# A change to a kernel

A Trainium2 kernel in raw Bass. Each change is traced through the code before it is run; then its result is given, and at the end why.

## The inputs

From the reference program:

~~~python
D_MODEL = 1024
BATCH = 1
SEQ = 512
DEPTH = 1
CHUNK = 64
N_LEFT_CHUNKS = 8
BAND = (N_LEFT_CHUNKS + 1) * CHUNK
HEAD_DIM = 64
N_HEADS_A = 8
N_HEADS_B = 8
WIDTH_A = N_HEADS_A * HEAD_DIM
WIDTH_B = N_HEADS_B * HEAD_DIM
POOL_WINDOWS = (2, 4, 8, 16)
N_POOL_GROUPS = len(POOL_WINDOWS)
POOL_GROUP_DIM = D_MODEL // 8
WIDTH_C = N_POOL_GROUPS * POOL_GROUP_DIM
N_BRANCHES = 3
MAX_REL_DIST = 2 * CHUNK
REL_TABLE = MAX_REL_DIST + CHUNK
D_FF = 2816
CONV_WIDTH = 3
Q_BLOCK = 128
EPS = 1e-6
IN_SIZES = (WIDTH_A, WIDTH_A, WIDTH_A, WIDTH_B, WIDTH_B, WIDTH_B, WIDTH_C,
            N_BRANCHES * D_MODEL)
IN_COLS = sum(IN_SIZES)
IN_SPLITS = [int(v) for v in np.cumsum(IN_SIZES)[:-1]]
kernel_name = "hybrid_chunk_causal_gated_branches"
_drawn_inputs = setup_inputs
def setup_inputs(seed: int = 0) -> dict:
    key = jax.random.key(seed)
    ks = jax.random.split(key, 20)
    f32 = jnp.float32
    n = lambda k, shape, s: jax.random.normal(k, shape, f32) * s
    L = DEPTH
    return {
        "x": n(ks[0], (BATCH, SEQ, D_MODEL), 1.0),
        "norm_mix": 1.0 + n(ks[1], (L, D_MODEL), 0.05),
        "w_in": n(ks[2], (L, D_MODEL, IN_COLS), D_MODEL ** -0.5),
        "b_gate": n(ks[3], (L, N_BRANCHES * D_MODEL), 0.1),
        "q_norm_a": 1.0 + n(ks[4], (L, HEAD_DIM), 0.05),
        "k_norm_a": 1.0 + n(ks[5], (L, HEAD_DIM), 0.05),
        "rel_bias_a": n(ks[6], (L, N_HEADS_A, REL_TABLE), 0.5),
        "w_pool": n(ks[7], (L, N_POOL_GROUPS, POOL_GROUP_DIM, POOL_GROUP_DIM), POOL_GROUP_DIM ** -0.5),
        "pool_scale": 1.0 + n(ks[8], (L, WIDTH_C), 0.1),
        "w_branch_a": n(ks[9], (L, WIDTH_A, D_MODEL), WIDTH_A ** -0.5),
        "w_branch_b": n(ks[10], (L, WIDTH_B, D_MODEL), WIDTH_B ** -0.5),
        "w_branch_c": n(ks[11], (L, WIDTH_C, D_MODEL), WIDTH_C ** -0.5),
        "w_out": n(ks[12], (L, D_MODEL, D_MODEL), D_MODEL ** -0.5),
        "norm_ffn": 1.0 + n(ks[13], (L, D_MODEL), 0.05),
        "w_up": n(ks[14], (L, D_MODEL, 2 * D_FF), D_MODEL ** -0.5),
        "conv_w": n(ks[15], (L, CONV_WIDTH, 2 * D_FF), CONV_WIDTH ** -0.5),
        "conv_b": n(ks[16], (L, 2 * D_FF), 0.02),
        "w_down": n(ks[17], (L, D_FF, D_MODEL), D_FF ** -0.5),
    }
def setup_inputs(seed=0):
    import zlib
    import numpy as np
    out = dict(_drawn_inputs(seed))
    spreads = {}
    factors = {'q_norm_a': 8.0, 'k_norm_a': 8.0, 'conv_b': 4.229}
    for name, (base, spread) in spreads.items():
        noise = np.random.default_rng([zlib.crc32(name.encode()), seed]).standard_normal(out[name].shape)
        drawn = base * np.exp(spread * noise) if base else spread * noise
        out[name] = __import__('jax').numpy.asarray(drawn.astype(out[name].dtype))
    for name, factor in factors.items():
        out[name] = (out[name] * factor).astype(out[name].dtype)
    return out
~~~

## The kernel

This version passes the check below. Parts that the changes do not touch are left out, as marked.

~~~python
import concourse.bass as bass
from concourse import mybir
from contextlib import ExitStack
FP32 = mybir.dt.float32
F32R = mybir.dt.float32r
ACT = mybir.ActivationFunctionType
ALU = mybir.AluOpType
P = 128
S = 512
TT = S // P
D = 1024
KD = D // P
HD = 64
# ... lines 14 to 17 left out
KF = FF // P
EPS = 1e-6
REL = 192
REL_ROW = 640
MASKED = -1e30
# ... lines 23 to 29 left out
N_SLOT = 10
# ... lines 31 to 38 left out
PROJ = (0, 1)
HEAD = (5, 2)
# ... lines 41 to 46 stand in the diff
    ctx = ExitStack()
    with ctx:
        def sb(name, shape, dt=FP32):
            return ctx.enter_context(nc.sbuf_tensor(name, shape, dt))
        def sem(name):
            return ctx.enter_context(nc.semaphore(name))
        def region(kb, *specs):
            with ExitStack() as scope:
                if kb:
                    scope.enter_context(nc.sbuf_tensor(f"below_{specs[0][0]}", [P, 256 * kb], FP32))
                return [scope.enter_context(nc.sbuf_tensor(n, s, d)) for n, s, d in specs]
        w_raw = sb("w_raw", [P, 2, UNIT])
        w_hi = sb("w_hi", [P, 2, UNIT], F32R)
        w_lo = sb("w_lo", [P, 2, UNIT], F32R)
# ... lines 61 to 67 stand in the diff
        rows = sb("rows", [P, 2, P])
        par = sb("par", [P, 2, P])
        eps = sb("eps", [P, 1])
        tok = sb("tok", [P, 6, TT])
        hstat = sb("hstat", [P, 2, 3, TT])
        qk_gain = sb("qk_gain", [P, 2])
        masked = sb("masked", [P, 2, HD])
        ident_b = sb("ident_b", [P, P], mybir.dt.bfloat16)
        causal_b = sb("causal_b", [P, P], mybir.dt.bfloat16)
        inv = sb("inv", [P, 3, 16])
        sb("line_pad", [P, 8])
        CW0, CW1, BG, GM, GF = (0, 0), (0, 44), (0, 88), (0, 112), (0, 120)
        CW2, CB, PSC, GQ, GK = (1, 0), (1, 44), (1, 88), (1, 92), (1, 93)
        def pcol(where, i):
            t, c = where
            return par[:, t, c + i:c + i + 1] if isinstance(i, int) else par[:, t, bass.ds(i + c, 1)]
        x_scaled, squares = region(0, ("x_scaled", [P, TT, D], FP32), ("squares", [P, TT, D], FP32))
        x_in, = region(64, ("x_in", [P, TT, D], FP32))
# ... lines 86 to 92 stand in the diff
            ("pt_hi", [P, SCORES], F32R), ("pt_lo", [P, SCORES], F32R),
# ... lines 94 to 100 stand in the diff
        keep = (keep0, keep1)
        u_pad, = region(64, ("u_pad", [P, 4, 16 + S], FP32))
        win, = region(73, ("win", [P, 2, 16 + S], FP32))
        pl_hi, = region(80, ("pl_hi", [P, 2, S], F32R))
        wp_hi, wp_lo, wp_raw = region(89, ("wp_hi", [P, 4, P], F32R), ("wp_lo", [P, 4, P], F32R),
                                      ("wp_raw", [P, 4, P], FP32))
        pl_lo, pl = region(96, ("pl_lo", [P, 2, S], F32R), ("pl", [P, S], FP32))
        x_re, m_hi, m_lo, oc_hi, oc_lo = region(
            64, ("x_re", [P, TT, D], FP32), ("m_hi", [P, KD, S], F32R), ("m_lo", [P, KD, S], F32R),
# ... lines 110 to 119 left out
        ps = ctx.enter_context(nc.psum_tensor("ps", [P, 8, S], FP32))
# ... lines 121 to 132 left out
                                                              sem("tok_step"), sem("rstd_ready"))
        xs_ready, xs_used, h_hi_ready, h_lo_ready = sem("xs_ready"), sem("xs_used"), sem("h_hi_ready"), sem("h_lo_ready")
# ... lines 135 to 146 stand in the diff
        keep_done, beta_done, scan_done = sem("keep_done"), sem("beta_done"), sem("scan_done")
        suffix_init = sem("suffix_init")
        t_done, pt_hi_ready, pt_lo_ready = sem("t_done"), sem("pt_hi_ready"), sem("pt_lo_ready")
        v_hi_ready, v_lo_ready = sem("v_hi_ready"), sem("v_lo_ready")
        pv_done, o_part_ready, o_sum_ready, o_hi_ready, o_lo_ready = (sem("pv_done"), sem("o_part_ready"), sem("o_sum_ready"), sem("o_hi_ready"),
                                                        sem("o_lo_ready"))
# ... lines 153 to 156 left out
        win_ready = sem("win_ready")
# ... lines 158 to 173 left out
        def r32(ap):
            return ap.bitcast(FP32)
        def own(h):
            return slice(HD * h, HD * h + HD)
# ... lines 178 to 191 left out
        def _(sp):
# ... lines 193 to 215 left out
            for src, (t, c) in ((q_norm_a, GQ), (k_norm_a, GK)):
                for i in range(2):
                    sp.dma_start(rows[c:c + 1, t, i * HD:(i + 1) * HD], src[:, :]).then_inc(rows_landed, 16)
# ... lines 219 to 263 left out
        def _(pool):
# ... lines 265 to 281 left out
            pool.tensor_tensor(w_lo[:, 1, :], w_raw[:, 1, :], r32(w_hi[:, 1, :]), ALU.subtract).then_inc(lo_ready, 1)
# ... lines 283 to 285 left out
            windows = bass.AP(frow_dram.tensor, 0, [[REL_ROW, 8], [1, P], [1, S]])
            def bias_load(hh, h):
                if not (isinstance(hh, int) and hh < 2):
                    pool.wait_ge(negmax_ready, hh * 4 - 4)
                pool.dma_start(bias_rev[:, h, :], windows[hh, :, :]).then_inc(bias_landed, 16)
                pool.wait_ge(bias_landed, hh * 16 + 16)
                pool.tensor_tensor(bias_rev[0:HD, h, 0:HD], masked[0:HD, 0, :], masked[0:HD, 1, :], ALU.add)\
# ... lines 293 to 319 stand in the diff
                w = WINDOWS[g]
                pool.wait_ge(u_stored, i + 1)
# ... lines 322 to 324 left out
                while width < w:
                    lo = 2 * width - 1
                    dst = win[:, n % 2, :]
                    ins = pool.tensor_tensor(dst[:, lo:16 + S], src[:, lo:16 + S],
                                             src[:, lo - width:16 + S - width], ALU.add)
                    src, width, n = dst, 2 * width, n + 1
                    if width < w:
                        step += 1
# ... lines 333 to 341 stand in the diff
                    pool.wait_ge(sg_ready, j + 1)
                    pool.tensor_tensor(sg[:, i, :], sg[:, i, :], conv_out[:, 2 * i, :], ALU.mult).then_inc(silu_ready, 1)
                    pool.wait_ge(silu_ready, j + 1)
                    pool.wait_ge(conv_done, j * 2 + 2)
                    pool.tensor_tensor(act_sb[:, j, :],
                                       sg[:, i, :], conv_out[:, 2 * i + 1, :], ALU.mult).then_inc(act_ready, 1)
        @block.scalar
        def _(act_e):
            a = act_e
            act = nc.scalar.activation
            def hi(n, slot):
                a.wait_ge(w_landed[slot], ((n // 2 + 1) * 32) if isinstance(n, int) else 0)
                if not (isinstance(n, int) and n < 2):
                    a.wait_ge(unit_done, n - 1)
                act(w_hi[:, slot, :], w_raw[:, slot, :], ACT.Copy).then_inc(hi_ready, 1)
            def hi_at(n, slot, half):
                a.wait_ge(w_landed[slot], half * 32 + 32)
                a.wait_ge(unit_done, n - 1)
                act(w_hi[:, slot, :], w_raw[:, slot, :], ACT.Copy).then_inc(hi_ready, 1)
            a.preload_act_table_set("natural_log_exp_and_others")
            a.wait_ge(const_ready, 1)
            for t in range(TT):
                a.wait_ge(x_landed[t], 16)
                act(squares[:, t, :], x_in[:, t, :], ACT.Square, accum_out=tok[:, 0, t:t + 1]).then_inc(ssq_done, 1)
                a.wait_ge(ssq_done, t + 1)
                act(tok[:, 2, t:t + 1], tok[:, 0, t:t + 1], ACT.Ln, scale=1.0 / D, bias=eps[:, :]).then_inc(ln_done, 1)
                a.wait_ge(ln_done, t + 1)
                act(tok[:, 3, t:t + 1], tok[:, 2, t:t + 1], ACT.Exp, scale=-0.5).then_inc(exp0_done, 1)
# ... lines 370 to 372 left out
            for k in range(KD):
                a.wait_ge(xs_used, k + 1)
                act(h_hi[:, k, :], ps[:, k, :], ACT.Copy, scale=g_mix[:, k:k + 1]).then_inc(h_hi_ready, 1)
            def after(n):
                hi(n + 2, n % 2)
            def proj_a(t, i, bank, used, prev):
# ... lines 379 to 397 stand in the diff
            proj_a(0, 0, 0, N_QK0 + 1, False)
            after(N_QK0)
# ... lines 400 to 406 stand in the diff
            after(N_VA + 2)
            after(N_VA + 3)
            act(v_a[:, :, :], ps[:, V_A_BANKS[0]:V_A_BANKS[0] + 4, :], ACT.Copy).then_inc(v_stored, 1)
# ... lines 410 to 412 left out
            act(v_b[:, 2:4, :], ps[:, V_B_BANKS[2]:V_B_BANKS[2] + 2, :], ACT.Copy).then_inc(v_stored, 1)
# ... lines 414 to 416 left out
            def attn_probs(s, h, branch):
# ... lines 418 to 423 left out
                else:
# ... lines 425 to 427 left out
                    act(keep[h][:, :], flat, ACT.Sigmoid, scale=-0.125).then_inc(keep_done, 1)
                    act(pa[h][:, 0:SCORES], flat, ACT.Sigmoid, scale=0.125).then_inc(beta_done, 1)
            def v_split_hi(s, v, pair):
                if not (isinstance(s, int) and s == 0):
                    a.wait_ge(pv_done, s * 2)
                for h in range(2):
                    last = act(v_st[:, h, :, own(h)], v[:, :, bass.ds(pair * P + h * HD, HD)], ACT.Copy)
                last.then_inc(v_hi_ready, 1)
            def pt_split_hi(s, h, first):
# ... lines 437 to 439 left out
                flat = ps[:, HEAD[h]:HEAD[h] + 3, :].rearrange("p b c -> p (b c)")[:, 0:SCORES]
                act(pt_hi[:, :], flat, ACT.Copy).then_inc(pt_hi_ready, 1)
# ... lines 442 to 452 stand in the diff
                act(dst, ps[:, bank, :], ACT.Identity, bias=pcol(BG, g)).then_inc(gate_stored, 1)
            def slot_a(s, proj):
                b = s * 4 + N_SLOT
                half = s * 2 + N_SLOT // 2
                first = s == 0
                t = s * 2 + 2
                attn_probs(s, 0, "A")
                attn_probs(s, 1, "A")
                pt_split_hi(s, 0, first)
                if proj == "A":
                    proj_a(t, 0, PROJ[0], b + 1, True)
                else:
                    a.wait_ge(unit_done, b + 1)
                    act(qk_hi[:, 0, :], ps[:, PROJ[0], :], ACT.Copy).then_inc(qk_hi_ready, 1)
# ... lines 467 to 494 stand in the diff
                attn_probs(s, 0, "B")
                attn_probs(s, 1, "B")
                a.wait_ge(unit_done, b + 1)
                act(qk_hi[:, 0, :], ps[:, PROJ[0], :], ACT.Copy).then_inc(qk_hi_ready, 1)
                hi_at(b + 2, 0, half + 1)
                pt_split_hi(s, 0, False)
                a.wait_ge(unit_done, b + 2)
                act(qk_hi[:, 1, :], ps[:, PROJ[1], :], ACT.Copy).then_inc(qk_hi_ready, 1)
# ... lines 503 to 516 stand in the diff
            slot_a(3, "B")
            a.preload_act_table(ACT.Sigmoid)
            with a.Fori(4, 7) as s:
                slot_b(s)
            s, b = 7, N_SLOT + 28
            half = b // 2
            attn_probs(s, 0, "B")
            attn_probs(s, 1, "B")
            def u_store(i, bank):
# ... lines 526 to 528 left out
                act(u_pad[:, GROUPS[i], 16:16 + S], ps[:, bank, :], ACT.Copy).then_inc(u_stored, 1)
            u_store(0, PROJ[0])
            hi_at(b + 2, 0, half + 1)
            pt_split_hi(s, 0, False)
            u_store(1, PROJ[1])
# ... lines 534 to 540 stand in the diff
                a.wait_ge(pl_ready, i + 1)
                if i >= 2:
                    a.wait_ge(mix_done, i - 1)
                act(pl_hi[:, i % 2, :], pl[:, :], ACT.Copy).then_inc(pl_hi_ready, 1)
            def oc_split_hi(i):
                a.wait_ge(mix_done, i + 1)
                g = GROUPS[i]
                act(oc_hi[:, g, :], ps[:, MIX + i, :], ACT.Copy, scale=pcol(PSC, g)).then_inc(oc_hi_ready, 1)
            hi_at(b + 4, 0, half + 2)
# ... lines 550 to 556 stand in the diff
            gate_store(14, PROJ[0], b + 5)
            hi(b + 6, 0)
# ... lines 559 to 567 left out
            with a.Fori(0, KD // 2) as mm:
                for i in range(2):
# ... lines 570 to 579 left out
                    act(mg[:, 3, :], ps[:, 4 * i + 2, :], ACT.Sigmoid, bias=pcol(BG, m + 2 * KD)).then_inc(sig_c, 1)
                    hi_at(n + 4, i, h3 + ((N_MERGE + 3 * i + 4) // 2))
                    a.wait_ge(mg_ready, m + 1)
                    act(m_hi[:, m, :], mg[:, 0, :], ACT.Copy).then_inc(m_hi_ready, 1)
            a.preload_act_table_set("natural_log_exp_and_others")
            def x1_square(t):
                a.wait_ge(x1_ready, t + 1)
                act(sq_x1[:, :], x1[:, t, :], ACT.Square, accum_out=tok[:, 0, t:t + 1]).then_inc(x1_ssq, 1)
# ... lines 588 to 594 left out
            for k in range(KD):
                a.wait_ge(x1_t_done, k + 1)
                act(h_hi[:, k, :], ps[:, k, :], ACT.Copy, scale=pcol(GF, k)).then_inc(h2_hi, 1)
            x1_square(2)
            x1_square(3)
            act(tok[:, 2, :], tok[:, 0, :], ACT.Ln, scale=1.0 / D, bias=eps[:, :]).then_inc(x1_ln, 1)
            a.wait_ge(x1_ln, 1)
            act(tok[:, 3, :], tok[:, 2, :], ACT.Exp, scale=-0.5).then_inc(x1_exp, 1)
# ... lines 603 to 605 left out
            act(r_ffn[:, :], ps[:, 4, :], ACT.Copy).then_inc(r_ready, 1)
            def up(jj, first):
                for i in range(2):
                    j = jj * 2 + i
                    n = jj * 4 + (N_UP + 2 * i)
                    for gv in range(2):
# ... lines 612 to 617 left out
                        act(conv_out[:, e, :], conv_in[:, e, 2:2 + S], ACT.Identity, scale=pcol(CW2, j + KF * gv),
                            bias=pcol(CB, j + KF * gv)).then_inc(tap_init, 1)
                    a.wait_ge(conv_done, jj * 4 + (2 * i + 1))
                    act(sg[:, i, :], conv_out[:, 2 * i, :], ACT.Sigmoid).then_inc(sg_ready, 1)
            def a_split(k, slot, first):
# ... lines 623 to 625 left out
                act(a_hi[:, slot, :], act_sb[:, k, :], ACT.Copy).then_inc(a_hi_ready, 1)
# ... lines 627 to 632 left out
            with a.Fori(0, KF // 2 - 1) as kk:
                for i in range(2):
                    hi_at(kk * 2 + (N_DOWN + i + 2), i, kk + (N_DOWN // 2 + 1))
                    a_split(kk * 2 + (i + 2), i, False)
        @block.vector
        def _(d):
            v = nc.vector
            def lo(n, slot):
# ... lines 641 to 650 stand in the diff
                ms, r, c = tok[:, 1, t:t + 1], tok[:, 3, t:t + 1], tok[:, 4, t:t + 1]
                d.wait_ge(ssq_done, t + 1)
                v.tensor_scalar(ms, tok[:, 0, t:t + 1], 1.0 / D, EPS, ALU.mult, ALU.add).then_inc(tok_step, 1)
                d.wait_ge(exp0_done, t + 1)
                d.wait_ge(tok_step, 2 * t + 1)
                v.scalar_tensor_tensor(out=c, in0=r, scalar=ms, in1=r, op0=ALU.mult, op1=ALU.mult).then_inc(tok_step, 1)
                d.wait_ge(tok_step, 2 * t + 2)
                v.tensor_scalar(c, c, -0.5, 1.5, ALU.mult, ALU.add).then_inc(rstd_ready, 1)
                d.wait_ge(rstd_ready, t + 1)
                v.tensor_scalar(x_scaled[:, t, :], x_in[:, t, :], r, c, ALU.mult, ALU.mult).then_inc(xs_ready, 1)
            lo(N_QK0, 0)
            d.wait_ge(gmix_ready, 1)
            for k in range(KD):
                d.wait_ge(h_hi_ready, k + 1)
                v.scalar_tensor_tensor(out=h_lo[:, k, :], in0=ps[:, k, :], scalar=g_mix[:, k:k + 1],
                                       in1=r32(h_hi[:, k, :]), op0=ALU.mult, op1=ALU.subtract).then_inc(h_lo_ready, 1)
            d.wait_ge(rel_landed, 16)
            v.tensor_scalar(frow[:, 0, 64:64 + REL], frow[:, 1, 0:REL], 8.0, None, ALU.mult).then_inc(frow_ready, 1)
            d.wait_ge(frow_ready, 1)
# ... lines 670 to 690 stand in the diff
                d.wait_ge(qk_hi_ready, t + 1)
                v.tensor_tensor(qk_lo[:, i, :], qk_raw[:, i, :], r32(qk_hi[:, i, :]), ALU.subtract)\
                    .then_inc(qk_lo_ready, 1)
            d.wait_ge(lo_ready, N_VA)
            lo(N_VA, 0)
# ... lines 696 to 706 stand in the diff
            hat_lo(0, 0)
            hat_lo(1, 1)
            for u in range(5):
                lo(N_VB + u, u % 2)
            d.wait_ge(v_b_half, 1)
            v.tensor_copy(v_b[:, 0:2, :], ps[:, V_B_BANKS[0]:V_B_BANKS[0] + 2, :]).then_inc(v_b_stored, 1)
            lo(N_VB + 5, 1)
            def scores_of(h, c, n):
                return ps[:, HEAD[h]:HEAD[h] + 3, :].rearrange("p b c -> p (b c)")[:, c:c + n]
            def softmax_logits(s, h):
                for qt, c, n in segs():
                    v.tensor_tensor_reduce(out=pa[h][:, c:c + n], in0=scores_of(h, c, n), in1=bias_rev[:, h, n - 1::-1],
                                           scale=-0.125, scalar=-MASKED, op0=ALU.add, op1=ALU.min,
# ... lines 720 to 747 left out
            def v_split_lo(s, vv, pair):
                d.wait_ge(v_hi_ready, s + 1)
                for h in range(2):
                    last = v.tensor_tensor(v_st[:, h, :, own(1 - h)], vv[:, :, bass.ds(pair * P + h * HD, HD)],
                                           r32(v_st[:, h, :, own(h)]), ALU.subtract)
                last.then_inc(v_lo_ready, 1)
            def pt_split_lo(s, h):
                d.wait_ge(pt_hi_ready, s * 2 + h + 1)
# ... lines 756 to 763 stand in the diff
                    .then_inc(qk_lo_ready, 1)
            def slot_a(s, proj):
# ... lines 766 to 773 left out
                softmax_logits(s, 1)
                softmax_scale(s, 1)
# ... lines 776 to 790 stand in the diff
                    hat_lo(t + 1, 1)
                o_sum_up(s, 1)
                lo(b + 4, 0)
                if proj == "A":
                    v_split_lo(s + 1, v_a, s + 1)
                else:
                    v_split_lo(s + 1, v_b, s - 3)
                lo(b + 5, 1)
            def slot_b(s):
                b = s * 4 + N_SLOT
                t = s * 2 + 2
                stick_scan(s, 0)
                stick_weights(s, 0)
# ... lines 804 to 809 stand in the diff
                lo(b + 3, 1)
                o_sum_up(s, 0)
                pt_split_lo(s, 1)
                lo(b + 4, 0)
                o_sum_up(s, 1)
                v_split_lo(s + 1, v_b, s - 3)
                lo(b + 5, 1)
            v_split_lo(0, v_a, 0)
# ... lines 818 to 826 left out
            with d.Fori(4, 7) as s:
# ... lines 828 to 831 left out
            stick_scan(s, 0)
# ... lines 833 to 838 stand in the diff
            o_sum_up(s, 0)
            pt_split_lo(s, 1)
            v.memset(inv[:, 0, :], 1.0).then_inc(inv_step, 1)
            d.wait_ge(inv_step, 1)
            v.tensor_tensor_scan(inv[:, 1, :], inv[:, 0, :], inv[:, 0, :], 0.0, ALU.add, ALU.bypass).then_inc(inv_step, 1)
# ... lines 844 to 846 left out
            v.tensor_tensor(wp_lo[:, :, :], wp_raw[:, :, :], r32(wp_hi[:, :, :]), ALU.subtract).then_inc(wp_lo_ready, 1)
            d.wait_ge(inv_step, 3)
            def pooled(i):
                g = GROUPS[i]
                w = WINDOWS[g]
                d.wait_ge(win_ready, i + 1)
# ... lines 853 to 855 left out
                v.scalar_tensor_tensor(out=pl[:, :], in0=sums[:, 16:], scalar=1.0 / w, in1=u_pad[:, g, 16:],
                                       op0=ALU.mult, op1=ALU.subtract).then_inc(pl_step, 1)
                d.wait_ge(pl_step, 2 * i + 1)
                v.tensor_tensor(pl[:, 0:w - 1], sums[:, 16:15 + w], inv[:, 2, 0:w - 1], ALU.mult).then_inc(pl_step, 1)
# ... lines 860 to 862 left out
            def pooled_lo(i):
                d.wait_ge(pl_hi_ready, i + 1)
                v.tensor_tensor(pl_lo[:, i % 2, :], pl[:, :], r32(pl_hi[:, i % 2, :]), ALU.subtract)\
                    .then_inc(pl_lo_ready, 1)
            def oc_split_lo(i):
                g = GROUPS[i]
                d.wait_ge(oc_hi_ready, i + 1)
                v.scalar_tensor_tensor(out=oc_lo[:, g, :], in0=ps[:, MIX + i, :], scalar=pcol(PSC, g),
                                       in1=r32(oc_hi[:, g, :]), op0=ALU.mult, op1=ALU.subtract).then_inc(oc_lo_ready, 1)
            pooled(0)
            lo(b + 4, 0)
# ... lines 874 to 879 stand in the diff
            lo(b + 6, 0)
# ... lines 881 to 885 left out
            lo(b + 7, 1)
            oc_split_lo(2)
            oc_split_lo(3)
            def merge(mm, i, first):
                m = mm * 2 + i
                n = mm * 6 + (N_MERGE + 3 * i)
                bank = 4 * i
# ... lines 893 to 899 left out
                v.tensor_tensor(mg[:, 1, :], ps[:, bank + 1, :], gm[1], ALU.mult).then_inc(mg_step, 1)
                d.wait_ge(mg_step, m * 3 + 1)
                v.tensor_tensor(mg[:, 0, :], mg[:, 0, :], mg[:, 1, :], ALU.add).then_inc(mg_step, 1)
# ... lines 903 to 905 left out
                v.tensor_tensor(mg[:, 2, :], ps[:, bank + 3, :], mg[:, 3, :], ALU.mult).then_inc(mg_step, 1)
                d.wait_ge(mg_step, m * 3 + 3)
                v.tensor_tensor(mg[:, 0, :], mg[:, 0, :], mg[:, 2, :], ALU.add).then_inc(mg_ready, 1)
# ... lines 909 to 911 left out
                v.tensor_tensor(m_lo[:, at, :], mg[:, 0, :], r32(m_hi[:, at, :]), ALU.subtract).then_inc(m_lo_ready, 1)
# ... lines 913 to 921 left out
            for t in range(TT):
# ... lines 923 to 926 left out
                v.tensor_tensor(x1[:, t, :].rearrange("p (h c) -> p h c", h=2), ps[:, 2 * t:2 * t + 2, :],
                                x_re[:, t, :].rearrange("p (h c) -> p h c", h=2), ALU.add).then_inc(x1_ready, 1)
            lo(N_UP + 1, 1)
            for k in range(KD):
                d.wait_ge(h2_hi, k + 1)
                v.scalar_tensor_tensor(out=h_lo[:, k, :], in0=ps[:, k, :], scalar=pcol(GF, k), in1=r32(h_hi[:, k, :]),
                                       op0=ALU.mult, op1=ALU.subtract).then_inc(h2_lo, 1)
            ms, r, c, r1 = (tok[:, i, :] for i in (1, 3, 4, 5))
            d.wait_ge(x1_ssq, TT)
            v.tensor_scalar(ms, tok[:, 0, :], -0.5 / D, -0.5 * EPS, ALU.mult, ALU.add).then_inc(ffn_step, 1)
            d.wait_ge(x1_exp, 1)
            d.wait_ge(ffn_step, 1)
            v.tensor_tensor(c, r, r, ALU.mult).then_inc(ffn_step, 1)
            d.wait_ge(ffn_step, 2)
            v.tensor_tensor(c, c, ms, ALU.mult).then_inc(ffn_step, 1)
            d.wait_ge(ffn_step, 3)
            v.scalar_tensor_tensor(out=r1, in0=c, scalar=1.5, in1=r, op0=ALU.add, op1=ALU.mult).then_inc(ffn_step, 1)
# ... lines 944 to 956 left out
            def taps(jj, i, gv):
# ... lines 958 to 960 left out
                v.scalar_tensor_tensor(out=conv_out[:, e, :], in0=conv_in[:, e, 1:1 + S], scalar=pcol(CW1, j + KF * gv),
                                       in1=conv_out[:, e, :], op0=ALU.mult, op1=ALU.add).then_inc(tap1_done, 1)
                d.wait_ge(tap1_done, count)
                v.scalar_tensor_tensor(out=conv_out[:, e, :], in0=conv_in[:, e, 0:S], scalar=pcol(CW0, j + KF * gv),
                                       in1=conv_out[:, e, :], op0=ALU.mult, op1=ALU.add).then_inc(conv_done, 1)
            def conv_input(jj, i, gv):
                n, e = jj * 4 + (N_UP + 2 * i), 2 * i + gv
                d.wait_ge(unit_done, n + gv + 1)
                v.tensor_tensor(conv_in[:, e, 2:2 + S], ps[:, e, :], r_ffn[:, :], ALU.mult).then_inc(cin_ready, 1)
# ... lines 970 to 986 left out
            def a_split(k, slot):
                d.wait_ge(a_hi_ready, k + 1)
                src = act_sb[:, k, :]
                v.tensor_tensor(a_lo[:, slot, :], src, r32(a_hi[:, slot, :]), ALU.subtract).then_inc(a_lo_ready, 1)
# ... lines 991 to 1006 left out
        def _(pe):
            mm3 = nc.tensor.matmul
# ... lines 1009 to 1039 left out
            def values(n0, banks, u):
                pe.wait_ge(lo_ready, n0 + u + 1)
                for kk in range(2):
                    k = 2 * u + kk
                    for t in range(TT):
# ... lines 1045 to 1047 left out
                                       w_lo[:, u % 2, c], k == 0, k == KD - 1)
                        if n0 == N_VB and k == KD - 1 and t == 1:
# ... lines 1050 to 1064 stand in the diff
                flat = [ps[:, HEAD[h]:HEAD[h] + 3, :].rearrange("p b c -> p (b c)") for h in range(2)]
                masks = attn == "B"
                if masks:
                    for qt in (3, 2, 1, 0):
                        c = S_OFF[qt] + qt * P
                        for h in range(2):
                            mm3(flat[h][:, c:c + P], ident_b[:, :], causal_b[:, :], start=qt != 0, stop=False,
# ... lines 1072 to 1099 left out
            def slot_begin(s, attn):
# ... lines 1101 to 1104 left out
                else:
                    pe.wait_ge(o_sum_ready, s * 2)
# ... lines 1107 to 1111 left out
            def slot_a(s, proj):
                b = s * 4 + N_SLOT
                t = s * 2 + 2
                slot_begin(s, "A")
                tile_of(b, 0, PROJ[0])
                transposes(s, 0)
                if not (isinstance(s, int) and s == 0):
                    pe.wait_ge(gate_stored, s * 2)
# ... lines 1120 to 1133 stand in the diff
                b = s * 4 + N_SLOT
                slot_begin(s, "B")
# ... lines 1136 to 1138 left out
                if proj == "B":
# ... lines 1140 to 1167 left out
            pe.wait_ge(o_sum_ready, 16)
# ... lines 1169 to 1174 left out
            def merge(mm, i, first):
                m = mm * 2 + i
                n = mm * 6 + (N_MERGE + 3 * i)
                bank = 4 * i
                sl = (i, 1 - i, i)
                pe.wait_ge(lo_ready, n + 1)
                if not first:
# ... lines 1182 to 1188 stand in the diff
                        last = product(ps[:, bank + br, :], w_hi[:, sl[0], c], w_lo[:, sl[0], c],
                                       o_hi[:, KB * br + k, :], o_lo[:, KB * br + k, :], k == 0, k == KB - 1)
                last.then_inc(unit_done, 1)
                if first and i == 0:
                    pe.wait_ge(o_sum_ready, 16)
                tile_of(n + 1, sl[1], bank + 2)
# ... lines 1195 to 1241 left out
            def spread_r():
                pe.wait_ge(diag_ready, 1)
                mm3(ps[:, 4, :], ones_all[:, :], r_lo[:, :, :], start=True, stop=False)
                mm3(ps[:, 4, :], ones_all[:, :], r_hi[:, :, :], start=False, stop=True).then_inc(r_in_psum, 1)
# ... lines 1246 to 1298 left out
~~~

## The check

Each version is built for the chip and then run in the instruction-level simulator with its race detector on. The run must end, and the outputs must be finite and agree with the reference within bounds. A version can fail by a data race, a semaphore race, a deadlock, NaN or inf, wrong values, a read of memory that it has not written, or a refusal by the build. The simulator fills memory that was never written with NaN and refuses most reads of bytes that still belong to an earlier tile.

## Change 1, to the kernel above

~~~diff
--- before.py
+++ after.py
@@ -41,6 +41,7 @@
 V_A_BANKS = (2, 3, 4, 5)
 V_B_BANKS = (6, 7, 0, 1)
 PAR_BANK = 6
+SS_BANK = 6
 MIX = 4
 def build(nc, x, norm_mix, w_in, b_gate, q_norm_a, k_norm_a, rel_bias_a, w_pool, pool_scale,
           w_branch_a, w_branch_b, w_branch_c, w_out, norm_ffn, w_up, conv_w, conv_b, w_down, out):
@@ -61,7 +62,7 @@
         h_hi = sb("h_hi", [P, KD, S], F32R)
         h_lo = sb("h_lo", [P, KD, S], F32R)
         ident = sb("ident", [P, P])
-        ones_heads = sb("ones_heads", [P, P])
+        ones_heads = sb("ones_heads", [P, P], F32R)
         ones_all = sb("ones_all", [P, P], F32R)
         g_row = sb("g_row", [KD, P])
         g_mix = sb("g_mix", [P, KD])
@@ -86,7 +87,7 @@
         frow, = region(32, ("frow", [8, 2, REL_ROW], FP32))
         o_hi, o_lo, gates = region(0, ("o_hi", [P, 2 * KB, S], F32R), ("o_lo", [P, 2 * KB, S], F32R),
                                    ("gates", [P, 2 * KD, S], FP32))
-        (v_a, v_b, bias_rev, pa1, qk_hi, qk_lo, pt_hi, pt_lo, v_st, pa0, qk_raw, sq, rn, nt, o_sum) = region(
+        (v_a, v_b, bias_rev, pa1, qk_hi, qk_lo, pt_hi, pt_lo, v_st, pa0, qk_raw, sq, rn, nt, o_other, o_sum) = region(
             64, ("v_a", [P, TT, WB], FP32), ("v_b", [P, TT, WB], FP32), ("bias_rev", [P, 2, S], FP32),
             ("pa1", [P, 3 * P * 8], FP32),
             ("qk_hi", [P, 2, S], F32R), ("qk_lo", [P, 2, S], F32R),
@@ -94,7 +95,7 @@
             ("v_st", [P, 2, TT, P], F32R),
             ("pa0", [P, SCORES], FP32),
             ("qk_raw", [P, 2, S], FP32), ("sq", [P, 2, S], FP32), ("rn", [P, 2, S], FP32), ("nt", [P, 2, S], FP32),
-            ("o_sum", [P, 2, S], FP32))
+            ("o_other", [P, S], FP32), ("o_sum", [P, S], FP32))
         pa = (pa0, pa1)
         keep0, keep1, suffix = region(64 + 59, ("keep0", [P, SCORES], FP32), ("keep1", [P, SCORES], FP32),
                                     ("suffix", [P, SCORES + TT], FP32))
@@ -135,12 +136,11 @@
         frow_step, frow_ready, bias_ready = sem("frow_step"), sem("frow_ready"), sem("bias_ready")
         v_b_half = sem("v_b_half")
         v_stored, v_b_stored = sem("v_stored"), sem("v_b_stored")
-        proj_raw, proj_sq = sem("proj_raw"), sem("proj_sq")
-        ss_done, ms_done, lnq_done, expq_done, newton_step, rn_ready = (
-            sem("ss_done"), sem("ms_done"), sem("lnq_done"), sem("expq_done"), sem("newton_step"), sem("rn_ready"))
-        newton_q = sem("newton_q")
+        proj_raw, proj_sq, sq_lo_ready = sem("proj_raw"), sem("proj_sq"), sem("sq_lo_ready")
+        ss_done, lnq_done, expq_done, newton_step = (sem("ss_done"), sem("lnq_done"), sem("expq_done"),
+                                                     sem("newton_step"))
         heads_step = sem("heads_step")
-        refined, gain_ready = sem("refined"), sem("gain_ready")
+        gain_ready = sem("gain_ready")
         hat_ready, qk_hi_ready, qk_lo_ready = sem("hat_ready"), sem("qk_hi_ready"), sem("qk_lo_ready")
         s_done, negmax_ready, exp_done, recip_done, p_ready = (
             sem("s_done"), sem("negmax_ready"), sem("exp_done"), sem("recip_done"), sem("p_ready"))
@@ -293,27 +293,9 @@
                     .then_inc(bias_ready, 1)
             bias_load(0, 0)
             bias_load(1, 1)
-            def newton_k(pair):
-                pool.wait_ge(expq_done, pair * 2 + 2)
-                pool.tensor_tensor(nt[:, 1, :], rn[:, 1, :], rn[:, 1, :], ALU.mult).then_inc(newton_step, 1)
-                pool.wait_ge(newton_step, pair + 1)
-                pool.tensor_tensor(nt[:, 1, :], nt[:, 1, :], sq[:, 1, :], ALU.mult).then_inc(rn_ready, 1)
-            def o_split_lo(s, h):
-                pool.wait_ge(o_hi_ready, s * 2 + h + 1)
-                pool.tensor_tensor(o_lo[own(h), s, :], o_sum[own(h), h, :], r32(o_hi[own(h), s, :]), ALU.subtract)\
-                    .then_inc(o_lo_ready, 1)
-                pool.wait_ge(o_lo_ready, s * 2 + h + 1)
-            newton_k(0)
             with pool.Fori(0, 3) as s:
                 bias_load(s * 2 + 2, 0)
                 bias_load(s * 2 + 3, 1)
-                newton_k(s + 1)
-                pool.wait_ge(rn_ready, s + 2)
-                o_split_lo(s, 0)
-                o_split_lo(s, 1)
-            with pool.Fori(3, 7) as s:
-                o_split_lo(s, 0)
-                o_split_lo(s, 1)
             pool.wait_ge(p_ready, 16)
             step = 0
             for i, g in enumerate(GROUPS):
@@ -333,9 +315,6 @@
                         ins.then_inc(win_step, 1)
                         pool.wait_ge(win_step, step)
                 ins.then_inc(win_ready, 1)
-                if i < 2:
-                    pool.wait_ge(win_ready, i + 1)
-                    o_split_lo(7, i)
             with pool.Fori(0, KF // 2) as jj:
                 for i in range(2):
                     j = jj * 2 + i
@@ -379,19 +358,14 @@
                 a.wait_ge(unit_done, used)
                 if prev:
                     a.wait_ge(qk_lo_ready, t - 1)
+                act(qk_hi[:, i, :], ps[:, bank, :], ACT.Square)
+                act(sq[:, i, :], ps[:, bank, :], ACT.Square).then_inc(proj_sq, 1)
                 act(qk_raw[:, i, :], ps[:, bank, :], ACT.Copy).then_inc(proj_raw, 1)
-                act(sq[:, i, :], ps[:, bank, :], ACT.Square).then_inc(proj_sq, 1)
-            def norms_a(t, bank):
-                for i in range(2):
-                    a.wait_ge(ss_done, t + (i + 1))
-                    act(sq[:, i, :], ps[:, bank + i, :], ACT.Identity, scale=1.0 / HD, bias=eps[:, :])\
-                        .then_inc(ms_done, 1)
-                for i in range(2):
-                    a.wait_ge(ms_done, t + (i + 1))
-                    act(rn[:, i, :], sq[:, i, :], ACT.Ln).then_inc(lnq_done, 1)
-                for i in range(2):
-                    a.wait_ge(lnq_done, t + (i + 1))
-                    act(rn[:, i, :], rn[:, i, :], ACT.Exp, scale=-0.5).then_inc(expq_done, 1)
+            def norms_a(pair):
+                a.wait_ge(ss_done, pair * 2 + 2)
+                act(rn[:, :, :], ps[:, SS_BANK:SS_BANK + 2, :], ACT.Ln, scale=1.0 / HD, bias=eps[:, :]).then_inc(lnq_done, 1)
+                a.wait_ge(lnq_done, pair + 1)
+                act(rn[:, :, :], rn[:, :, :], ACT.Exp, scale=-0.5).then_inc(expq_done, 1)
             def hat_hi(t, i):
                 a.wait_ge(hat_ready, t + 1)
                 act(qk_hi[:, i, :], qk_raw[:, i, :], ACT.Copy).then_inc(qk_hi_ready, 1)
@@ -400,7 +374,7 @@
             proj_a(1, 1, 1, N_QK0 + 2, False)
             after(N_QK0 + 1)
             after(N_VA)
-            norms_a(0, 6)
+            norms_a(0)
             after(N_VA + 1)
             hat_hi(0, 0)
             hat_hi(1, 1)
@@ -442,11 +416,11 @@
             def o_part(s, h):
                 a.wait_ge(pv_done, s * 2 + h + 1)
                 if not (isinstance(s, int) and s == 0):
-                    a.wait_ge(o_lo_ready, s * 2 + (h - 1))
-                act(o_sum[own(1 - h), h, :], ps[own(1 - h), HEAD[h], :], ACT.Copy).then_inc(o_part_ready, 1)
-            def o_split_hi(s, h):
-                a.wait_ge(o_sum_ready, s * 2 + h + 1)
-                act(o_hi[own(h), s, :], o_sum[own(h), h, :], ACT.Copy).then_inc(o_hi_ready, 1)
+                    a.wait_ge(o_sum_ready, s * 2 + (h - 1))
+                act(o_other[own(1 - h), :], ps[own(1 - h), HEAD[h], :], ACT.Copy).then_inc(o_part_ready, 1)
+            def o_split_hi(s):
+                a.wait_ge(o_sum_ready, s * 2 + 2)
+                act(o_hi[:, s, :], o_sum[:, :], ACT.Copy).then_inc(o_hi_ready, 1)
             def gate_store(g, bank, used):
                 a.wait_ge(unit_done, used)
                 dst = gates[:, g, :]
@@ -467,28 +441,27 @@
                 hi_at(b + 2, 0, half + 1)
                 if proj == "A":
                     proj_a(t + 1, 1, PROJ[1], b + 2, True)
-                    o_part(s, 0)
-                    norms_a(t, HEAD[0] + 1)
                 else:
                     a.wait_ge(unit_done, b + 2)
                     act(qk_hi[:, 1, :], ps[:, PROJ[1], :], ACT.Copy).then_inc(qk_hi_ready, 1)
-                    o_part(s, 0)
+                o_part(s, 0)
+                hi_at(b + 3, 1, half + 1)
                 pt_split_hi(s, 1, False)
-                hi_at(b + 3, 1, half + 1)
-                o_split_hi(s, 0)
+                if proj == "A":
+                    norms_a(s + 1)
                 hi_at(b + 4, 0, half + 2)
                 gate_store(s * 2, PROJ[0], b + 3)
                 o_part(s, 1)
                 if proj == "A":
                     hat_hi(t, 0)
                     hat_hi(t + 1, 1)
-                o_split_hi(s, 1)
                 if proj == "A":
                     v_split_hi(s + 1, v_a, s + 1)
                 else:
                     v_split_hi(s + 1, v_b, s - 3)
                 gate_store(s * 2 + 1, PROJ[1], b + 4)
                 hi_at(b + 5, 1, half + 2)
+                o_split_hi(s)
             def slot_b(s):
                 b = s * 4 + N_SLOT
                 half = s * 2 + N_SLOT // 2
@@ -503,14 +476,13 @@
                 hi_at(b + 3, 1, half + 1)
                 o_part(s, 0)
                 pt_split_hi(s, 1, False)
-                o_split_hi(s, 0)
                 hi_at(b + 4, 0, half + 2)
                 gate_store(s * 2, PROJ[0], b + 3)
                 o_part(s, 1)
-                o_split_hi(s, 1)
                 v_split_hi(s + 1, v_b, s - 3)
                 gate_store(s * 2 + 1, PROJ[1], b + 4)
                 hi_at(b + 5, 1, half + 2)
+                o_split_hi(s)
             v_split_hi(0, v_a, 0)
             for s in range(3):
                 slot_a(s, "A")
@@ -534,7 +506,6 @@
             hi_at(b + 3, 1, half + 1)
             o_part(s, 0)
             pt_split_hi(s, 1, False)
-            o_split_hi(s, 0)
             a.wait_ge(wp_landed, 16)
             act(wp_hi[:, :, :], wp_raw[:, :, :], ACT.Copy).then_inc(wp_hi_ready, 1)
             def pl_hi_split(i):
@@ -550,7 +521,7 @@
             u_store(2, PROJ[0])
             pl_hi_split(0)
             o_part(s, 1)
-            o_split_hi(s, 1)
+            o_split_hi(s)
             pl_hi_split(1)
             u_store(3, PROJ[1])
             hi_at(b + 5, 1, half + 2)
@@ -641,10 +612,10 @@
                 d.wait_ge(hi_ready, n + 1)
                 v.tensor_tensor(w_lo[:, slot, :], w_raw[:, slot, :], r32(w_hi[:, slot, :]), ALU.subtract)\
                     .then_inc(lo_ready, 1)
-            v.memset(ones_heads[:, :], 0.0).then_inc(heads_step, 1)
+            v.memset(r32(ones_heads[:, :]), 0.0).then_inc(heads_step, 1)
             d.wait_ge(heads_step, 1)
-            v.memset(ones_heads[0:HD, 0:HD], 1.0)
-            v.memset(ones_heads[HD:P, HD:P], 1.0).then_inc(heads_step, 1)
+            v.memset(r32(ones_heads[0:HD, 0:HD]), 1.0)
+            v.memset(r32(ones_heads[HD:P, HD:P]), 1.0).then_inc(heads_step, 1)
             d.wait_ge(gmix_in_psum, 1)
             v.tensor_copy(g_mix[:, :], ps[:, 0, 0:KD]).then_inc(gmix_ready, 1)
             for t in range(TT):
@@ -670,21 +641,21 @@
             v.tensor_copy(frow[:, 0, 0:64], frow[:, 0, 64:65].to_broadcast([8, 64])).then_inc(frow_ready, 1)
             v.tensor_copy(frow[:, 0, 64 + REL:], frow[:, 0, 63 + REL:64 + REL].to_broadcast([8, REL_ROW - 64 - REL]))\
                 .then_inc(frow_ready, 1)
-            def newton_half_q(pair):
-                d.wait_ge(expq_done, pair * 2 + 1)
-                v.tensor_tensor(nt[:, 0, :], rn[:, 0, :], rn[:, 0, :], ALU.mult).then_inc(newton_q, 1)
-                d.wait_ge(newton_q, pair * 2 + 1)
-                v.tensor_tensor(nt[:, 0, :], nt[:, 0, :], sq[:, 0, :], ALU.mult).then_inc(newton_q, 1)
+            def squares_lo(t, i):
+                d.wait_ge(proj_sq, t + 1)
+                v.tensor_tensor(qk_lo[:, i, :], sq[:, i, :], r32(qk_hi[:, i, :]), ALU.subtract).then_inc(sq_lo_ready, 1)
+            def newton(pair):
+                d.wait_ge(expq_done, pair + 1)
+                v.tensor_tensor(nt[:, :, :], rn[:, :, :], rn[:, :, :], ALU.mult).then_inc(newton_step, 1)
+                d.wait_ge(newton_step, pair * 3 + 1)
+                v.scalar_tensor_tensor(out=nt[:, :, :], in0=ps[:, SS_BANK:SS_BANK + 2, :], scalar=HD * EPS, in1=nt[:, :, :],
+                                       op0=ALU.add, op1=ALU.mult).then_inc(newton_step, 1)
+                d.wait_ge(newton_step, pair * 3 + 2)
+                v.scalar_tensor_tensor(out=nt[:, :, :], in0=nt[:, :, :], scalar=-3.0 * HD, in1=rn[:, :, :],
+                                       op0=ALU.add, op1=ALU.mult).then_inc(newton_step, 1)
             def hat(pair, i):
-                t = pair * 2 + i
-                if i == 0:
-                    d.wait_ge(newton_q, t + 2)
-                else:
-                    d.wait_ge(rn_ready, pair + 1)
-                d.wait_ge(proj_raw, t + 1)
-                v.scalar_tensor_tensor(out=nt[:, i, :], in0=nt[:, i, :], scalar=-3.0, in1=rn[:, i, :],
-                                       op0=ALU.add, op1=ALU.mult).then_inc(refined, 1)
-                d.wait_ge(refined, t + 1)
+                d.wait_ge(newton_step, pair * 3 + 3)
+                d.wait_ge(proj_raw, pair * 2 + i + 1)
                 v.scalar_tensor_tensor(out=qk_raw[:, i, :], in0=qk_raw[:, i, :], scalar=qk_gain[:, i:i + 1],
                                        in1=nt[:, i, :], op0=ALU.mult, op1=ALU.mult).then_inc(hat_ready, 1)
             def hat_lo(t, i):
@@ -696,11 +667,13 @@
             d.wait_ge(par_in_psum, 1)
             v.tensor_copy(par[:, :, :], ps[:, PAR_BANK, 0:2 * P].rearrange("p (t c) -> p t c", t=2)).then_inc(par_ready, 1)
             d.wait_ge(par_ready, 1)
-            v.tensor_scalar(qk_gain[:, :], par[:, GQ[0], GQ[1]:GQ[1] + 2], -0.5, None, ALU.mult).then_inc(gain_ready, 1)
+            v.tensor_scalar(qk_gain[:, :], par[:, GQ[0], GQ[1]:GQ[1] + 2], -0.5 / HD, None, ALU.mult).then_inc(gain_ready, 1)
             d.wait_ge(gain_ready, 1)
+            squares_lo(0, 0)
+            squares_lo(1, 1)
             lo(N_VA + 1, 1)
             lo(N_VA + 2, 0)
-            newton_half_q(0)
+            newton(0)
             hat(0, 0)
             hat(0, 1)
             lo(N_VA + 3, 1)
@@ -756,8 +729,11 @@
                 v.tensor_tensor(pt_lo[:, :], scores_of(h, 0, SCORES), r32(pt_hi[:, :]), ALU.subtract).then_inc(pt_lo_ready, 1)
             def o_sum_up(s, h):
                 d.wait_ge(o_part_ready, s * 2 + h + 1)
-                v.tensor_tensor(o_sum[own(h), h, :], ps[own(h), HEAD[h], :], o_sum[own(1 - h), h, :], ALU.add)\
+                v.tensor_tensor(o_sum[own(h), :], ps[own(h), HEAD[h], :], o_other[own(1 - h), :], ALU.add)\
                     .then_inc(o_sum_ready, 1)
+            def o_split_lo(s):
+                d.wait_ge(o_hi_ready, s + 1)
+                v.tensor_tensor(o_lo[:, s, :], o_sum[:, :], r32(o_hi[:, s, :]), ALU.subtract).then_inc(o_lo_ready, 1)
             def raw_lo(t, i):
                 d.wait_ge(qk_hi_ready, t + 1)
                 v.tensor_tensor(qk_lo[:, i, :], ps[:, PROJ[i], :], r32(qk_hi[:, i, :]), ALU.subtract)\
@@ -776,15 +752,20 @@
                 pt_split_lo(s, 0)
                 if proj == "B":
                     raw_lo(t, 0)
+                else:
+                    squares_lo(t, 0)
                 lo(b + 2, 0)
+                if s:
+                    o_split_lo(s - 1)
                 if proj == "B":
                     raw_lo(t + 1, 1)
+                else:
+                    squares_lo(t + 1, 1)
                 o_sum_up(s, 0)
+                lo(b + 3, 1)
+                pt_split_lo(s, 1)
                 if proj == "A":
-                    newton_half_q(s + 1)
-                pt_split_lo(s, 1)
-                lo(b + 3, 1)
-                if proj == "A":
+                    newton(s + 1)
                     hat(s + 1, 0)
                     hat(s + 1, 1)
                     hat_lo(t, 0)
@@ -804,6 +785,7 @@
                 stick_scan(s, 1)
                 raw_lo(t, 0)
                 lo(b + 2, 0)
+                o_split_lo(s - 1)
                 pt_split_lo(s, 0)
                 stick_weights(s, 1)
                 raw_lo(t + 1, 1)
@@ -833,6 +815,7 @@
             stick_weights(s, 0)
             stick_scan(s, 1)
             lo(b + 2, 0)
+            o_split_lo(s - 1)
             pt_split_lo(s, 0)
             stick_weights(s, 1)
             lo(b + 3, 1)
@@ -874,6 +857,7 @@
             pooled_lo(0)
             o_sum_up(s, 1)
             pooled(1)
+            o_split_lo(s)
             pooled_lo(1)
             lo(b + 5, 1)
             pooled(2)
@@ -1050,15 +1034,16 @@
                             last.then_inc(v_b_half, 1)
                 last.then_inc(unit_done, 1)
             def sumsq(t, i, bank):
-                pe.wait_ge(proj_sq, t + 1)
-                mm3(ps[:, bank, :], ones_heads[:, :], sq[:, i, :], start=True, stop=True).then_inc(ss_done, 1)
+                pe.wait_ge(sq_lo_ready, t + 1)
+                mm3(ps[:, bank, :], ones_heads[:, :], qk_lo[:, i, :], start=True, stop=False)
+                mm3(ps[:, bank, :], ones_heads[:, :], qk_hi[:, i, :], start=False, stop=True).then_inc(ss_done, 1)
             values(N_VA, V_A_BANKS, 0)
             pe.wait_ge(par_ready, 1)
-            sumsq(0, 0, 6)
-            sumsq(1, 1, 7)
+            sumsq(0, 0, SS_BANK)
+            sumsq(1, 1, SS_BANK + 1)
             for u in range(1, 4):
                 values(N_VA, V_A_BANKS, u)
-            pe.wait_ge(ms_done, 2)
+            pe.wait_ge(newton_step, 2)
             for u in range(4):
                 values(N_VB, V_B_BANKS, u)
             def scores(s, attn):
@@ -1120,14 +1105,18 @@
                 tile_of(b + 1, 1, PROJ[1])
                 output(s, 0)
                 if proj == "A":
-                    sumsq(t, 0, HEAD[0] + 1)
-                    sumsq(t + 1, 1, HEAD[0] + 2)
+                    sumsq(t, 0, SS_BANK)
                 transposes(s, 1)
-                if proj == "B":
+                if proj == "A":
+                    sumsq(t + 1, 1, SS_BANK + 1)
+                    pe.wait_ge(proj_raw, t + 1)
+                else:
                     pe.wait_ge(qk_lo_ready, s * 2 + 3)
                 tile_of(b + 2, 0, PROJ[0])
                 output(s, 1)
-                if proj == "B":
+                if proj == "A":
+                    pe.wait_ge(proj_raw, t + 2)
+                else:
                     pe.wait_ge(qk_lo_ready, s * 2 + 4)
                 tile_of(b + 3, 1, PROJ[1])
             def slot_b(s, proj):
@@ -1182,7 +1171,7 @@
                     pe.wait_ge(mg_ready, m - 1)
                 for br in range(2):
                     if first and i == 0:
-                        pe.wait_ge(o_lo_ready, 16)
+                        pe.wait_ge(o_lo_ready, 8)
                         pe.wait_ge(gate_stored, 2 * KD - 1 + br)
                     for k in range(KB):
                         c = slice((KB * br + k) * P, (KB * br + k) * P + P)
~~~

### Trace

1. Hunks in order.
 - `SS_BANK = 6`. `ones_heads` becomes F32R.
 - `o_sum` [P,2,S] becomes `o_other` [P,S] plus `o_sum` [P,S].
 - Semaphores: `sq_lo_ready` is new; `ms_done`, `rn_ready`, `newton_q` and `refined` go.
 - Pool loses `newton_k`, `o_split_lo` and the `win_ready` wait for i<2.
 - ACT: `proj_a` writes squares to `qk_hi` and `sq`, then raw. `norms_a` is one Ln and one Exp over both tiles. `o_part` waits on `o_sum_ready`. `o_split_hi` runs once per slot, in `slot_a` and `slot_b` at its end.
 - DVE: memsets go through `r32`; `squares_lo`, `newton`, a rescaled `qk_gain` and `o_split_lo` are added.
 - PE: `sumsq` is two matmuls. It waits `newton_step` 2, `proj_raw` t+1 and t+2, and `o_lo_ready` 8.

2. Space. Before `qk_raw` the region holds 8+8+4+12+4+4+5+5+4+5 = 59 KiB, so `qk_raw` is at 123, `sq` 127, `rn` 131, `nt` 135, `o_other` 139 and `o_sum` 141 to 143. `suffix` ends just past 138. The total is unchanged and no overlay moves onto `o_other`.

3. Arithmetic. Previously the value was (r²·ms − 3)·r·gain·(−0.5), with ms = ss/64 + eps. Now (ss + 64·eps)·r² = 64·ms·r², then −192 is added, giving 64·(ms·r² − 3), and the gain is −0.5/64. The two agree. `sq` minus rounded `qk_hi` leaves the residue in `qk_lo`; both products against exact ones are added in one bank, start True then False. Precision holds.

4. Can `squares_lo` read `qk_hi` before it is written? The first Square has no increment, but the second, later on strict-FIFO ACT, carries `proj_sq`; the passing `v_split_hi` also signals only its last instruction. `wait_ge(proj_sq, t + 1)` covers both, and `qk_hi_ready` receives no extra count.

5. Do the squares overwrite `qk_hi`/`qk_lo` while scores read them? In slot s=1, b=14 and t=4: `proj_a(4,0)` waits `unit_done` 15. `tile_of(b,...)` is issued after `slot_begin`, and the Trainium skill (TensorE) says matmuls complete in program order, so the scores have finished. `squares_lo` follows through `proj_sq`. For `sq` and `qk_raw`, `qk_lo_ready` 3 is `hat_lo(2,0)`, past the previous reads. `hat_hi` overwrites `qk_hi` only after hat, newton, Exp, Ln and `ss_done` 2·pair+2, which ends both matmuls' reads.

6. PSUM banks 6 and 7. Initially PE waits `par_ready` before bank 6. `newton(0)` reads both banks in its second step, and PE waits `newton_step` 2 before `values(N_VB)` writes (6,7,0,1). That same wait also protects banks 0 and 1 from the raw copies, which now follow `proj_sq`. Exp and Ln follow both raw copies on ACT, and newton follows Exp, so the wait reaches them. In a slot, head 0 owns 5,6,7; `squares_lo(t,0)` is after `pt_split_lo(s,0)` on DVE, so `sumsq` into 6 finds both evacuations finished. The next scores need hats that come after newton's read. `output(s,1)` and the head 1 transposes use 2 to 4. No two engines meet.

7. PROJ banks. `proj_raw` counts 2 at the start, and slot s raises it to t+1 and t+2. PE waits t+1 before `tile_of(b+2,0,PROJ[0])` and t+2 before `PROJ[1]`. Raw is the last of the three ACT reads, so all are covered.

8. Deadlock, slot s=0, b=10, t=2.
 - PE: tile 10, transposes 0, tile 11, output 0, sumsq 0, transposes 1, sumsq 1, tile 12, output 1, tile 13.
 - ACT: pt_hi 0, squares 0, hi 12, squares 1, o_part 0, hi 13, pt_hi 1, norms, hi 14, gate, o_part 1, hats.
 - DVE: pt_lo 0, squares_lo 0, lo 12, squares_lo 1, o_sum 0, lo 13, pt_lo 1, newton, hats, o_sum 1.
 - ACT's pt_hi 1 needs transposes 1, which need only squares_lo 0; norms need squares_lo 1, issued by DVE before anything depending on norms. `o_split_hi(0)` needs `o_sum_ready` 2, whose `o_part(0,1)` and hat splits come earlier on ACT. No cycle.
 - The prologue is acyclic too: squares_lo follows `par_ready`, and lo N_VA+3 follows the hats while PE waits `newton_step` after `values`.

9. `o_other` is shared by the heads. Head 0 writes partitions 64–127, head 1 writes 0–63. `o_part(s,0)` waits 2s−1, the count left by `o_sum_up(s-1,0)`; head 1 waits 2s. `o_sum` is overwritten by `o_sum_up(s,0)`, but `o_split_lo(s-1)` precedes it in `slot_a` (when s>0), in `slot_b` and in slot 7, and waits `o_hi_ready` s, so the ACT read is over as well. For s=4, 6 and 7 the waits are 4, 6 and 7. The last, `o_split_lo(7)`, waits 8. `o_lo_ready` totals 8, matching PE.

10. Tail. ACT runs `pl_hi_split(0)`, `o_part(7,1)`, `o_split_hi(7)`, `pl_hi_split(1)`; DVE runs `pooled_lo(0)`, `o_sum_up(7,1)`, `pooled(1)`, `o_split_lo(7)`, `pooled_lo(1)`. Each wait points backwards. Pool no longer waits on ACT.

11. Does the removed `win_ready` wait open a race on `win`? It used to sit between groups 0/1 and 1/2. The old pass for h=1 also linked group 2 indirectly to `pooled(0)`, through `o_hi_ready` 16. The reuse guard is among lines 322–324, which are left out. Group 1 in the old code had no path to `pooled(0)` from the removed block, since `o_hi_ready` 15 does not depend on it; so any needed guard at group 1 stands elsewhere. Nothing printed shows a failure, though this stays open.

12. Operands. `ones_heads` is filled through an fp32 view with 0.0 and 1.0 by DVE, ahead of `sq_lo_ready`, so it is written before PE reads it. `o_split_lo` has two SBUF inputs starting at partition 0. `newton` has one PSUM input, as the Trainium skill's PSUM page requires, and reads it as fp32. In `o_sum_up` only one input is in SBUF.

13. Forecast. No fault follows from the printed lines. The riskiest new access is `values(N_VB)` overwriting banks 6, 7, 0 and 1 after newton's read and the late raw copy; `pe.wait_ge(newton_step, 2)` closes it. Residual risk lies in the hidden window guard and in builder rules on F32R producers. A pass is expected.

Verdict before the run: it passes the check (chance of passing: 82 in 100).

### Result

The version failed with a data race.

~~~text
RaceCondition: Single-core race (core 0)
WRITE(o_sum) without proper synchronization with prior op READ(o_sum) which is DVE instruction #143, but this WRITE is only synchronized with DVE instructions through #140.
Prior Instruction I-1847 : DVE TensorTensor wait:S[o_hi_ready]>=1 out=[dt.float32r@o_lo_set:[[4096, 128], [1, 512]]] in=[dt.float32@o_sum_set:[[512, 128], [1, 512]], dt.float32@o_hi_set:[[4096, 128], [1, 512]]] op=AluOpType.subtract  update:S[o_lo_ready]++1
Current Instruction I-1851 : DVE TensorTensor wait:S[o_part_ready]>=3 out=[dt.float32@o_sum_set:[[512, 64], [1, 512]]] in=[dt.float32@ps_set+2560:[[4096, 64], [1, 512]], dt.float32@o_other_set+32768:[[512, 64], [1, 512]]] op=AluOpType.add  update:S[o_sum_ready]++1
~~~

## Trying a fix

The message names a prior read of `o_sum`, DVE #143, the subtract of `o_split_lo(0)`, and a write by `o_sum_up(1, 0)`, which waits `o_part_ready` 3. That write is synchronized with DVE only through #140. In slot 1 `o_split_lo(s - 1)` precedes `o_sum_up(s, 0)` on one queue, but ACT's `o_part(1, 0)` needs no `o_lo_ready`, so its increment proves nothing about the subtract. The change set this off by moving the split to DVE and reusing one `o_sum` without the old wait on `o_lo_ready`. A repair can make DVE wait for the subtract's completion before either half is rewritten. One wait inside `o_split_lo` serves slots 1 to 7, including `slot_b` and the tail. No second printed access with this slip was found.

~~~diff
--- before.py
+++ after.py
@@ -735,4 +735,5 @@
                 d.wait_ge(o_hi_ready, s + 1)
                 v.tensor_tensor(o_lo[:, s, :], o_sum[:, :], r32(o_hi[:, s, :]), ALU.subtract).then_inc(o_lo_ready, 1)
+                d.wait_ge(o_lo_ready, s + 1)
             def raw_lo(t, i):
                 d.wait_ge(qk_hi_ready, t + 1)
~~~

`o_split_lo(s)` adds the increment that brings `o_lo_ready` to s + 1, so the new wait depends only on instructions already issued by DVE and cannot add a cycle. Both later `o_sum_up` writes then follow the read. The loop form uses the same expression as the `o_hi_ready` wait, and no space or total changes. The remaining risk is a fault hidden behind the first, chiefly the left-out window guard in the tail or left-out waits on counts that changed. Chance of passing: 83 in 100.

The patched version passed the check.

The run confirms that the detector accepts the order `o_split_lo` to `o_sum_up`; the patched version was not run on a chip. The patch cures the fault with slightly more order than needed: `squares_lo(t + 1, 1)` and other work after the split now also waits, and the wait in `o_split_lo(7)` guards no printed rewrite. A wait for `o_lo_ready` to reach s at the head of `o_sum_up(s, 0)`, from slot 1 on, would also order the rewrite after the read, without placing the wait ahead of that work.

## Why change 1 failed

The rule comes from the message: issue order on DVE is not accepted as synchronization, so a semaphore path or an explicit drain must cover the earlier read. Before the change, `o_part` waited `o_lo_ready` for s * 2 + (h - 1), and its increment carried Pool's finished read on to DVE. Whether a chip would meet harm is unclear: the Trainium skill's PSUM page calls the VectorE queue strict FIFO, and `squares_lo` stands between the two instructions.

The trace in hindsight. Step 9 went wrong. It named the very pair, "`o_sum` is overwritten by `o_sum_up(s,0)`, but `o_split_lo(s-1)` precedes it", and closed it by program order on DVE. It checked ACT's read through `o_hi_ready` but not DVE's own read.

The printed code hinted at the rule: `d.wait_ge(newton_step, pair * 3 + 1)` and the removed `pool.wait_ge(o_lo_ready, s * 2 + h + 1)` both follow same-engine work. The diff also shows `a.wait_ge(o_lo_ready, ...)` turning into `a.wait_ge(o_sum_ready, ...)` in `o_part`. Followed backwards, the wait of `o_sum_up(1, 0)` reaches `o_sum_ready` 1, which predates `o_split_lo(0)`.

Step 13 therefore ranked the wrong access as riskiest, and its "No fault follows from the printed lines" was false. Step 10's "Pool no longer waits on ACT" is also false, without bearing on this failure: `pool.wait_ge(u_stored, i + 1)` still waits on ACT's `u_store`. The `win` doubt left open in step 11 was no fault for the checker: the patched version keeps that removal.

To carry over. When a read moves onto the engine that later overwrites the buffer, and an indirect wait on that read's semaphore is dropped, trace the overwriting instruction's waits back to the read's own increment or that of a later compute instruction on the same engine, or find an explicit drain between the two. For this race detector, issue order on DVE does not close a write after read.
